# A change to a kernel

A Trainium2 kernel in raw Bass for eight cores. Each change is traced through the code before it is run; then its result is given, and at the end why.

## The inputs

From the reference program:

~~~python
D_MODEL = 1024
BATCH = 1
SEQ = 1024
DEPTH = 1
CHUNK = 64
N_META = 16
N_HEADS = 8
HEAD_DIM = 64
V_HEAD_DIM = 2 * HEAD_DIM
QK_COLS = N_HEADS * 2 * HEAD_DIM
ATTN_WIDTH = N_HEADS * V_HEAD_DIM
ROPE_DIMS = HEAD_DIM // 4
ROPE_THETA = 500000.0
Q_BLOCK = 128
NEG_INF = -1e30
CONV_WIDTH = D_MODEL
CONV_K = 31
SPLIT_IDX = [QK_COLS, 2 * QK_COLS, 2 * QK_COLS + ATTN_WIDTH,
             2 * QK_COLS + ATTN_WIDTH + 2 * CONV_WIDTH]
IN_COLS = 2 * QK_COLS + ATTN_WIDTH + 2 * CONV_WIDTH + 2 * D_MODEL
PEER_HEADS = 8
PEER_KEYS = 128
PEER_N = PEER_KEYS * PEER_KEYS
PEER_DKEY = 256
PEER_TOPK = 16
PEER_TOKEN_BLOCK = 128
LN_EPS = 1e-5
DEEPNORM_ALPHA = (2 * DEPTH) ** 0.25
DEEPNORM_BETA = (8 * DEPTH) ** -0.25
kernel_name = "hybrid_diffattn_conformer_peer_block"
~~~

The reference program's inputs, by name, type and shape, before any split over the cores:

~~~text
x: float32 [1, 1024, 1024]
meta: float32 [16, 1024]
ln_in_g: float32 [1024]
ln_in_b: float32 [1024]
w_in: float32 [1, 1024, 7168]
b_in: float32 [1, 7168]
lambda_q1: float32 [1, 64]
lambda_k1: float32 [1, 64]
lambda_q2: float32 [1, 64]
lambda_k2: float32 [1, 64]
subln_g: float32 [1, 128]
w_attn_proj: float32 [1, 1024, 1024]
dw_kernel: float32 [1, 31, 1024]
dw_bias: float32 [1, 1024]
conv_ln_g: float32 [1, 1024]
conv_ln_b: float32 [1, 1024]
w_conv_proj: float32 [1, 1024, 1024]
b_conv_proj: float32 [1, 1024]
w_out: float32 [1, 1024, 1024]
b_out: float32 [1, 1024]
ln1_g: float32 [1, 1024]
ln1_b: float32 [1, 1024]
peer_wq: float32 [1, 1024, 2048]
peer_subkeys: float32 [1, 8, 2, 128, 128]
peer_u: float32 [1, 16384, 1024]
peer_v: float32 [1, 16384, 1024]
ln2_g: float32 [1, 1024]
ln2_b: float32 [1, 1024]
~~~

## The kernel

This version passes the check below. Parts that the changes do not touch are left out, as marked.

~~~python
import math
import concourse.bass as bass
from concourse import mybir
F32 = mybir.dt.float32
F32R = mybir.dt.float32r
U32 = mybir.dt.uint32
ACT = mybir.ActivationFunctionType
ALU = mybir.AluOpType
AX = mybir.AxisListType
CORES = 8
P = 128
D = 1024
KD = D // P
T = 1024
M = 16
L = T + M
CHUNK = 64
HEADS = 8
HD = 64
ROT = HD // 8
TAPS = 31
PAD = TAPS - 1
K = 16
KEYS = 128
HALF = 4
TILES = T // P + 1
BANK = 512
LN_EPS = 1e-5
ALPHA = 2.0 ** 0.25
LAM_INIT = 0.8 - 0.6 * math.exp(0.0)
LOWEST = -3.0e38
O_LIMIT = 1.6e18
MASKED = -1e30
OWN = PAD
META = PAD + T
COLS = PAD + L
C_QKV = 0
C_GLU = C_QKV + 12
C_QKV2 = C_GLU + 16
C_FILL = C_QKV2 + 12
FILL_GROUPS = [("gate", 0), ("gate", 1), ("conv", 0), ("gate", 2), ("conv", 1), ("gate", 3)]
C_ATTN = C_FILL + 4 * len(FILL_GROUPS)
C_OUT = C_ATTN + 8
C_QUERY = C_OUT + 8
C_U = C_QUERY + 16
C_V = C_U + 128
CHUNKS = C_V + 128
UGROUPS = 32
SEARCH = 2
PICKS = 29
CANDS = 4 * K + (K - 4) * 4
BATCH = 4
BATCHES = P // BATCH
GATES = [32 + 13 * b // 5 for b in range(BATCHES)]
COEFS = 120
WHOLE = [C_ATTN + x for x in (0, 1, 4, 5)] + [C_OUT + x for x in (4, 5, 6, 7)] + list(range(C_U + SEARCH + 4, C_U + SEARCH + 29))
BATCHES = P // BATCH
RUNS = [0, C_ATTN, C_U, C_V]
SPOTS = [(0, 1, 2, 3, 10, 11, 12, 13, 14, 15), (0, 1, 2, 3, 10, 11, 12, 13, 14, 15, 18, 19, 20, 21),
         (0, 1, 2, 3, 10, 11, 12, 13, 14), (0, 1, 2, 3, 10, 11, 12, 13, 14, 16, 17)]
HIGHS = [(4, 5, 6, 7, 8, 9)] * 2 + [(4, 5, 6, 7, 8)] * 2
LENT = {16: C_V - 1, 17: C_V - 1, 18: C_FILL + 16, 19: C_FILL + 16, 20: C_FILL + 16, 21: C_FILL + 16}
SLOTS = 22
# ... lines 64 to 81 left out
class Chain:
    def __init__(self, eng, sem):
        self.eng, self.sem, self.n = eng, sem, 0
    def mark(self, ins):
        ins.then_inc(self.sem, 1)
        self.n += 1
        return self.n
    def then(self, ins):
        self.eng.wait_ge(self.sem, self.mark(ins))
def row(ap, n=P):
    return ap.rearrange("(o d) -> o d", o=1).to_broadcast([n, ap.shape[0]])
def tile_cols(t):
    if t == TILES - 1:
        return META, M
    return OWN + t * P, P
def encoder_block(nc, A, out):
    def sem(name):
        return nc.alloc_semaphore(name=name)
    base = 16512
    def place(name, shape, at, dt=F32):
        return nc.alloc_sbuf_tensor_at(name, shape, dt, offset=base + at)
    KB = 1024
    identity = place("identity", [P, P], 0)
    X = 512 + 64 * KB
    TAIL = X + 128 * KB
    HT = COLS * KD * 4
    KT = X + 2 * HT
    VA = KT + HALF * L * 4
# ... lines 110 to 113 left out
    W = VA + TILES * BANK * 4
    h_own = place("h_own", [P, D], W)
    UP = W + 4 * KB
    u_pad = place("u_pad", [P, KD, PAD + P], UP)
    YC = UP + KD * (PAD + P) * 4
    y_conv = place("y_conv", [P, KD, P], YC)
    MK = YC + 4 * KB
    kmask = place("kmask", [P, L], MK, F32R)
    PR = MK + L * 4
# ... lines 123 to 125 left out
    part_slot = [place(f"part{j}", [P, D], x, F32R) for j, x in enumerate(slot_at)]
    ring = Ring()
    WT = PR + 2 * L * 4
    wT = place("wT", [P, TILES, P], WT)
    QT = WT + TILES * P * 4
    qT = place("qT", [P, HALF, P], QT)
    o_all = place("o_all", [P, HEADS, P], QT + 2 * KB)
    SM = QT + 6 * KB + 64
    xin = place("xin", [P, 2, D], VA)
    xn = place("xn", [P, 2, D], VA + 8 * KB)
    ln_g = place("ln_g", [P, D], UP)
    ln_b = place("ln_b", [P, D], UP + 4 * KB)
    k_tok = place("k_tok", [P, 2, BANK], PR)
    rot = place("rot", [P, 4, 8, ROT], PR + 4 * KB)
    glu_t = place("glu_t", [P, 2, PAD + P], YC)
    glu_a = place("glu_a", [P, 2, PAD + P], YC + 1280)
    glu_parts = place("glu_parts", [P, 2, PAD + P], YC + 2560)
    prod = [place("prod0", [P, 4, P], PR + 5 * KB), place("prod1", [P, 4, P], QT + 4 * KB)]
    mask_raw = place("mask_raw", [P, L], QT + 2 * KB)
    qk_bias = place("qk_bias", [P, D], WT)
    def beside(name, r):
        return place(name, [P, BANK], (X + r * COLS * 4 + 640 + 31) // 32 * 32)
    tg = [beside(f"tg{g}", KD + g) for g in range(4)]
    cd = [beside(f"cd{f}", KD + 4 + f) for f in range(2)]
    v_bias = [beside(f"v_bias{f}", KD + 6 + f) for f in range(2)]
# ... lines 151 to 165 left out
    G = X + 64 * KB
# ... lines 167 to 197 left out
    at = SM
    def small(name, shape, dt=F32):
        nonlocal at
        n = 4
        for x in shape[1:]:
            n *= x
        h = place(name, shape, at, dt)
        at += (n + 31) // 32 * 32
        return h
# ... lines 207 to 217 left out
    lam = small("lam", [P, 6])
    sub_g = small("sub_g", [P, 2])
    stats = small("stats", [P, 2, 6])
    mv = small("mv", [P, 2, 2])
    std = small("std", [P, 2, 2])
    negmax = small("negmax", [P, 2])
    sums = small("sums", [P, 2, 2])
    rr = small("rr", [P, 2, 2])
    o_ms = small("o_ms", [P, 5, HEADS])
    iota = small("iota", [P, KEYS])
    eps = small("eps", [P, 1])
    ln_sum = small("ln_sum", [P, 2, 3])
    PS = nc.alloc_psum_tensor("ps", [P, 8, BANK], F32)
    raw_in = [sem(f"raw_in{j}") for j in range(SLOTS)]
    hi_made, lo_made, used = sem("hi_made"), sem("lo_made"), sem("used")
    first_in, rope_in, mask_in, param_in = sem("first_in"), sem("rope_in"), sem("mask_in"), sem("param_in")
    qkb_in, vb_in = sem("qkb_in"), sem("vb_in")
    x_first = [sem("x_first0"), sem("x_first1")]
    x_in = [sem("x_in0"), sem("x_in1")]
    x_used, ln_var, ln_std, ln_xn = sem("x_used"), sem("ln_var"), sem("ln_std"), sem("ln_xn")
    ln_tr, ln_hi, ln_lo = sem("ln_tr"), sem("ln_hi"), sem("ln_lo")
    chain, act_chain, eps_set = sem("chain"), sem("act_chain"), sem("eps_set")
    halved, mask_made, lam_sum, lam_exp = sem("halved"), sem("mask_made"), sem("lam_sum"), sem("lam_exp")
    glu_copied, glu_sum, glu_ev, u_done, u_masked = sem("glu_copied"), sem("glu_sum"), sem("glu_ev"), sem("u_done"), sem("u_masked")
    tap_done, conv_done = sem("tap_done"), sem("conv_done")
# ... lines 243 to 252 left out
    m_done, m_tr, m_hi, m_lo, m_late = (sem("m_" + x) for x in ("done", "tr", "hi", "lo", "late"))
    o_late = sem("o_late")
    ln1_in, r_var, r_std, h1_done = (sem(x) for x in ("ln1_in", "r_var", "r_std", "h1_done"))
    h_tr, h_hi, h_lo, h_all = (sem("h_" + x) for x in ("tr", "hi", "lo", "all"))
    sub_in = sem("sub_in")
    qy_ev, qy_tr, qy_tev, qy_s, qy_sev = (sem("qy_" + x) for x in ("ev", "tr", "tev", "s", "sev"))
    cv_found, cv_exp, picked, p_tr, p_ev = (sem(x) for x in ("cv_found", "cv_exp", "picked", "p_tr", "p_ev"))
    ge, g_mm, g_ev = (sem(x) for x in ("ge", "g_mm", "g_ev"))
    hot_dve, hot_act, hot_bare = (sem(x) for x in ("hot_dve", "hot_act", "hot_bare"))
    vt, cf_done, ch, cl = sem("vt"), sem("cf_done"), sem("ch"), sem("cl")
    ln2_in, f_first, f_var, f_std = (sem(x) for x in ("ln2_in", "f_first", "f_var", "f_std"))
    f_done, f_out = sem("f_done"), sem("f_out")
    ATTN_ORDER = (2, 3, 0, 1, 6, 7, 4, 5)
    OUT_ORDER = (0, 1, 4, 5, 2, 3, 6, 7)
    def chunk_source(i):
        if C_ATTN <= i < C_OUT:
            return A["weights"][C_ATTN + ATTN_ORDER[i - C_ATTN]]
        if C_OUT <= i < C_QUERY:
            return A["weights"][C_OUT + OUT_ORDER[i - C_OUT]]
        if i < C_U:
            return A["weights"][i]
        return A["u"][i - C_U] if i < C_V else A["v"][i - C_V]
    def hi(i):
        return part_slot[ring.hi[i]][:, :]
    def lo(i):
        return part_slot[ring.lo[i]][:, :]
    def raw(i):
        return raw_slot[ring.raw[i]][:, :]
    five = PS[:, 0:5, :].rearrange("p b c -> p (b c)")
    S = [five[:, 0:L], five[:, 5 * BANK - L:5 * BANK]]
    REST = L - 2 * BANK
    KEY_RUNS = [[(0, BANK), (BANK, BANK), (2 * BANK, REST)], [(REST, BANK), (REST + BANK, BANK), (0, REST)]]
    W_AT = [(5, j * P) for j in range(4)] + [(6, P + j * P) for j in range(3)] + [(5, 0), (5, P)]
    W_RUNS = [(0, 4), (4, 3), (7, 2)]
    AHEAD = (2, 2)
    FILL = 7
    def fill_bank(g):
        return FILL if g < len(FILL_GROUPS) - 1 else 4
    def glu_bank(x):
        return W_AT[0][0] if x % 4 == 1 else FILL
    def half_tiles(bank, f, n=P):
        return PS[:, bank, :].rearrange("p (k c) -> p k c", k=4)[:, :, 0:n]
    LN_ROWS = [P] * 8 + [PAD + M]
    def ln_cols(j):
        if j < TILES - 1:
            return [(0, P, OWN + j * P)]
        return [(0, PAD, 0), (PAD, M, META)]
    def meta_part(j, c0):
        return j == TILES - 1 and c0 == META
    def ln_bank(f):
        return 6 + f
    def scaled_by_act(b):
        return b % 3 != 2
    def batch_count(b):
        return len([x for x in range(b + 1) if scaled_by_act(x) == scaled_by_act(b)])
    def fused(x):
        return x % 8 in (3, 6)
    def taps_until(u):
        return 4 * u if u <= TILES else 4 * TILES + 5 * (u - TILES)
    def qkv_first(half):
        return C_QKV2 if half else C_QKV
    def qkv_done(eng, half, u):
        first = qkv_first(half)
        if u == 0:
            eng.wait_ge(used, first + 4)
        elif u == TILES:
            eng.wait_ge(used, first + 8)
        elif u == 2 * TILES:
            eng.wait_ge(used, first + 12)
        else:
            eng.wait_ge(pj, half * 16 + (u if u < TILES else u - 1))
    def unit_bank(u):
        return 5 if u == 2 * TILES else u % 4
    def unit_tile(u):
        return 0 if u == 0 else (u - 1) % TILES
    with nc.Block() as block:
        @block.sync
        def _(sp):
            sp.dma_start(xin[:, 0, :], A["x"][0]).then_inc(x_first[0], 16)
            for dst, src in ((ln_g[:, :], row(A["ln_in_g"])), (ln_b[:, :], row(A["ln_in_b"])),
                             (identity[:, :], A["identity"])):
                sp.dma_start(dst, src).then_inc(first_in, 16)
            in_values = min(i for i in range(CHUNKS) if ring.raw[i] >= 18)
            for i in range(CHUNKS):
                if i == in_values:
                    sp.wait_ge(at_o, HEADS)
                if ring.raw_before[i] is not None:
                    sp.wait_ge(used, ring.raw_before[i] + 1)
                sp.dma_start(raw(i), chunk_source(i)).then_inc(raw_in[ring.raw[i]], 16)
                if i == 1:
                    sp.dma_start(xin[:, 1, :], A["x"][1]).then_inc(x_first[1], 16)
            sp.wait_ge(vt, 8)
            sp.dma_start(ln2_g[:, :], row(A["ln2_g"])).then_inc(ln2_in, 16)
            sp.dma_start(ln2_b[:, :], row(A["ln2_b"])).then_inc(ln2_in, 16)
            for f in range(2):
                w = slice(f * BANK, f * BANK + BANK)
                sp.wait_ge(f_done, f + 1)
                sp.dma_start(out[:, w], final[:, w]).then_inc(f_out, 16)
            sp.wait_ge(f_out, 32)
        @block.gpsimd
        def _(pool):
            for dst, src in ((cos_t[:, :, :], A["rope_cos"]), (sin_t[:, :, :], A["rope_sin"])):
                pool.dma_start(dst, src).then_inc(rope_in, 16)
            for j in range(2, TILES):
                pool.wait_ge(x_used, j - 1)
                if j < TILES - 1:
                    pool.dma_start(xin[:, j % 2, :], A["x"][j]).then_inc(x_in[j % 2], 16)
                else:
                    pool.dma_start(xin[0:PAD + M, j % 2, :], A["halo_meta"]).then_inc(x_in[j % 2], 16)
                if j == 2:
                    pool.dma_start(qk_bias[:, :], row(A["qk_bias"][0])).then_inc(qkb_in, 16)
            for dst, src in ((mask_raw[:, :], A["kmask"]), (qsel_raw[:, :], A["qsel"])):
                pool.dma_start(dst, src).then_inc(mask_in, 16)
            for dst, src in ((chan[:, :, :], A["chan"]), (taps[:, :, :], A["taps"]), (hmask[:, :], A["hmask"]),
                             (lamv[:, 0, :], row(A["lambda_q1"])), (lamv[:, 1, :], row(A["lambda_k1"])),
                             (lamv[:, 2, :], row(A["lambda_q2"])), (lamv[:, 3, :], row(A["lambda_k2"])),
                             (sub_g[:, 0:1], A["subln_col"]), (iota[:, :], A["iota"])):
                pool.dma_start(dst, src).then_inc(param_in, 16)
            pool.wait_ge(at_o, HALF)
            pool.dma_start(qk_bias[:, :], row(A["qk_bias"][1])).then_inc(qkb_in, 16)
            pool.wait_ge(used, C_FILL)
            def bias_rows(dst, name, halves, count):
                for g, half_row in zip(halves, dst):
                    pool.dma_start(half_row[:, :], row(A[name][g * BANK:g * BANK + BANK])).then_inc(count, 16)
            bias_rows(tg, "gate_bias", range(4), tgb_in)
            for dst, name, count in ((cd, "b_conv_proj", cdb_in), (v_bias, "v_bias", vb_in), (out_bias, "b_out", ln1_in),
                                     (ln1_g, "ln1_g", ln1_in), (ln1_b, "ln1_b", ln1_in)):
                bias_rows(dst, name, range(2), count)
            pool.wait_ge(used, C_OUT + 6)
            pool.dma_start(sub[:, :, :], A["subkeys"]).then_inc(sub_in, 16)
        @block.tensor
        def _(pe):
            def three(dst, w_hi, w_lo, x_hi, x_lo, first, last):
                nc.tensor.matmul(dst, w_hi, x_hi, start=first, stop=False)
                nc.tensor.matmul(dst, w_hi, x_lo, start=False, stop=False)
                return nc.tensor.matmul(dst, w_lo, x_hi, start=False, stop=last)
            def project(dst, x_hi, x_lo, first_chunk, quarters=range(4), halves=None):
                for q in quarters:
                    c = first_chunk + q
                    if halves is not None and q % 2 == 0:
                        pe.wait_ge(halves, q // 2 + 1)
                    pe.wait_ge(lo_made, ring.made[c])
                    for e in range(2):
                        k = 2 * q + e
                        w = slice(e * BANK, e * BANK + BANK)
                        ins = three(dst, x_hi[:, k, :], x_lo[:, k, :], hi(c)[:, w], lo(c)[:, w], k == 0, k == KD - 1)
                    ins.then_inc(used, 1)
            def whole(dst, xs, c, first, last):
                pe.wait_ge(raw_in[ring.raw[c]], ring.landed[c])
                for e in range(2):
                    ins = nc.tensor.matmul(dst, xs[e], raw(c)[:, e * BANK:e * BANK + BANK], start=first and e == 0,
                                           stop=last and e == 1)
                ins.then_inc(used, 1)
            def turn_half(src, f, banks, done, count):
                pe.wait_ge(done, f + 1)
                for k in range(4):
                    ins = nc.tensor.transpose(PS[:, banks[f], k * P:k * P + P],
                                              src[:, (4 * f + k) * P:(4 * f + k + 1) * P], identity[:, :])
                ins.then_inc(count, 1)
            def turn(src, banks, count):
                for f in range(2):
                    for k in range(4):
                        ins = nc.tensor.transpose(PS[:, banks[f], k * P:k * P + P],
                                                  src[:, (4 * f + k) * P:(4 * f + k + 1) * P], identity[:, :])
                    ins.then_inc(count, 1)
            def turn_ln(j):
                n = LN_ROWS[j]
                src = h_own[:, :] if j == 0 else xn[:, j % 2, :]
                pe.wait_ge(ln_xn, j + 1)
                if j:
                    pe.wait_ge(ln_lo, 2 * j)
                for f in range(2):
                    for k in range(4):
                        ins = nc.tensor.transpose(PS[:, ln_bank(f), k * P:k * P + n],
                                                  src[0:n, (4 * f + k) * P:(4 * f + k + 1) * P], identity[0:n, 0:n])
                    ins.then_inc(ln_tr, 1)
            pe.wait_ge(first_in, 48)
            def glu_piece(x):
                n = PAD + P
                if x % 4 == 1:
                    if x > 1:
                        pe.wait_ge(at_wt, 3 * (x // 4))
                elif x:
                    pe.wait_ge(glu_copied, x - 1 if x % 4 == 2 else x)
                bank = glu_bank(x)
                c = C_GLU + x
                pe.wait_ge(lo_made, ring.made[c])
                both = PS[:, bank, 0:2 * n].rearrange("p (s t) -> p s t", s=2)
                for k in range(KD):
                    w = slice(k * P, k * P + P)
                    if k == KD - 1:
                        nc.tensor.matmul(PS[:, bank, 0:n], lo(c)[:, w], hT_hi[:, k, 0:n], start=False, stop=False)
                    ins = nc.tensor.matmul(both, hi(c)[:, w], hT[:, :, k, 0:n], start=k == 0, stop=k == KD - 1)
                    if k < KD - 1:
                        nc.tensor.matmul(PS[:, bank, 0:n], lo(c)[:, w], hT_hi[:, k, 0:n], start=False, stop=False)
                ins.then_inc(used, 1)
            own_hi, own_lo = (x[:, :, OWN:OWN + P] for x in (hT_hi, hT_lo))
            def branch_piece(x):
                g, q = divmod(x, 4)
                conv = FILL_GROUPS[g][0] == "conv"
                if g == len(FILL_GROUPS) - 1:
                    pe.wait_ge(at_ex, 4 * HALF)
                elif g and q == 0:
                    pe.wait_ge(ga_ev, g)
                if conv and q == 0:
                    pe.wait_ge(z_lo, 2)
                project(PS[:, fill_bank(g), :], zT_hi if conv else own_hi, zT_lo if conv else own_lo, C_FILL + 4 * g,
                        [q])
            def stacked(bank, k, w_hi, w_lo):
                both, high_rows = metaT[:, k, :], metaT[:, k, 0:M]
                if k == KD - 1:
                    nc.tensor.matmul(PS[0:M, bank, :], high_rows, w_lo, start=False, stop=False)
                ins = nc.tensor.matmul(PS[0:3 * M, bank, :], both, w_hi, start=k == 0, stop=k == KD - 1)
                if k < KD - 1:
                    ins = nc.tensor.matmul(PS[0:M, bank, :], high_rows, w_lo, start=False, stop=False)
                return ins
# ... lines 469 to 495 left out
            def turn_qk(half, u):
                _, n = tile_cols(unit_tile(u))
                pe.wait_ge(qk_rope, half * 10 + u + 1)
                if u >= 2:
                    pe.wait_ge(tk_ev, half * 10 + u - 1)
                for h in range(HALF):
                    ins = nc.tensor.transpose(PS[:, 4 + u % 2, h * P:h * P + n], k_tok[0:n, u % 2, h * P:h * P + P],
                                              identity[0:n, 0:n])
                ins.then_inc(tk, 1)
            def scores(half, h):
                g = half * HALF + h
                def run(m, i, at, last):
                    r = slice(m * HD, m * HD + HD)
                    c, n = KEY_RUNS[m][i]
                    if at == 0:
                        nc.tensor.matmul(S[m][:, c:c + n], qT[r, h, :], kT[r, h, c:c + n], start=True, stop=False)
                        return
                    ins = nc.tensor.matmul(S[m][:, c:c + n], qsel[r, :], kmask[r, c:c + n], start=False, stop=True)
                    if last is not None:
                        ins.then_inc(last, 1)
# ... lines 516 to 542 left out
            def sum_values(half, h):
                g = half * HALF + h
                for j in range(TILES):
                    if j == 0:
                        pe.wait_ge(at_wt, 3 * g + 2)
                    elif j == W_RUNS[2][0]:
                        pe.wait_ge(at_wt, 3 * g + 3)
                    n = P if j < TILES - 1 else M
                    ins = nc.tensor.matmul(PS[:, 6, 0:P], wT[0:n, j, :], v_sb[0:n, j, h * P:h * P + P],
                                           start=(j == 0), stop=(j == TILES - 1))
                ins.then_inc(at_o, 1)
# ... lines 554 to 614 left out
            def early(dst, x_hi, x_lo, first_chunk, first, last):
                for e in range(2):
                    c = first_chunk + e
                    pe.wait_ge(lo_made, ring.made[c])
                    for y in range(2):
                        k, w = 2 * e + y, slice(y * BANK, y * BANK + BANK)
                        ins = three(dst, x_hi[:, k, :], x_lo[:, k, :], hi(c)[:, w], lo(c)[:, w], first and k == 0,
                                    last and k == 3)
                    ins.then_inc(used, 1)
            def late(dst, x, first_chunk, first, last):
                for e in range(2):
                    whole(dst, [x[:, 2 * e + y, :] for y in range(2)], first_chunk + e, first and e == 0, last and e == 1)
# ... lines 627 to 643 left out
            def turn_query(g):
                pe.wait_ge(qy_ev, g + 1)
                if g >= 2:
                    pe.wait_ge(qy_tev, g - 1)
                for j in range(4):
                    ins = nc.tensor.transpose(PS[:, 2 + g % 2, j * P:j * P + P], q_tok[:, g % 2, j * P:j * P + P],
                                              identity[:, :])
                ins.then_inc(qy_tr, 1)
            def score_query(g):
                pe.wait_ge(qy_tev, g + 1)
                if g >= 2:
                    pe.wait_ge(qy_sev, g - 1)
                for j in range(4):
                    ins = nc.tensor.matmul(PS[:, 4 + g % 2, j * P:j * P + P], qyT[:, g % 2, j, :],
                                           sub[:, 4 * g + j, :], start=True, stop=True)
                ins.then_inc(qy_s, 1)
# ... lines 660 to 668 left out
            def gate_batch(b):
                pe.wait_ge(hot_act if scaled_by_act(b) else hot_dve, batch_count(b))
                if b >= 2:
                    pe.wait_ge(g_ev, b - 1)
                for x in range(BATCH):
                    ins = nc.tensor.matmul(PS[:, b % 2, x * P:x * P + P], hot2[:, b % 2, x, :], hot1[:, b % 2, x, :],
                                           start=True, stop=True)
                ins.then_inc(g_mm, 1)
            def turn_act(b):
                pe.wait_ge(ge, b + 1)
                if b == 0:
                    pe.wait_ge(p_ev, 1)
                if b >= 2:
                    pe.wait_ge(cf_done, b - 1)
                for j in range(4):
                    ins = nc.tensor.transpose(PS[:, 2 + b % 2, j * P:j * P + P],
                                              act_tab[:, (4 * b + j) * P:(4 * b + j + 1) * P], identity[:, :])
                ins.then_inc(vt, 1)
# ... lines 687 to 710 left out
            def second(i, f):
                b, j = divmod(i, 4)
                c = C_V + i
                pe.wait_ge(lo_made, ring.made[c])
                w = slice(f * BANK, f * BANK + BANK)
                return three(PS[:, 4 + f, :], c_hi[:, b % 2, j, :], c_lo[:, b % 2, j, :], hi(c)[:, w], lo(c)[:, w],
                             i == 0, i == KEYS - 1)
            for b in range(KEYS // 4):
                if 2 <= b + 1 < KEYS // 4:
                    turn_act(b + 1)
                pe.wait_ge(cl, b + 1)
                for i in range(4 * b, 4 * b + 4):
                    if i < KEYS - 2:
                        second(i, 0)
                        second(i, 1).then_inc(used, 1)
            second(KEYS - 2, 0)
            second(KEYS - 1, 0).then_inc(f_first, 1)
            for i in (KEYS - 2, KEYS - 1):
                second(i, 1).then_inc(used, 1)
        @block.scalar
        def _(act):
            made = 0
            def high(upto):
                nonlocal made
                for i in range(made, min(upto, CHUNKS)):
                    if i in WHOLE:
                        continue
                    act.wait_ge(raw_in[ring.raw[i]], ring.landed[i])
                    if ring.parts_before[i] is not None:
                        act.wait_ge(used, ring.parts_before[i] + 1)
                    nc.scalar.activation(hi(i), raw(i), ACT.Copy).then_inc(hi_made, 1)
                made = max(made, min(upto, CHUNKS))
            c = Chain(act, act_chain)
            def ln_moments(j):
                n, u = LN_ROWS[j], j % 2
                act.wait_ge(x_in[u], 16 * (j // 2))
                act.wait_ge(ln_tr, 2 * (j - 1))
                total, shift, square = (ln_sum[0:n, u, x:x + 1] for x in range(3))
                c.then(nc.scalar.activation(xn[0:n, u, :], xin[0:n, u, :], ACT.Identity, accum_out=total))
                nc.scalar.activation(mv[0:n, u, 0:1], total, ACT.Copy, scale=1.0 / D)
                c.then(nc.scalar.activation(shift, total, ACT.Copy, scale=-1.0 / D))
                c.then(nc.scalar.activation(xn[0:n, u, :], xin[0:n, u, :], ACT.Square, bias=shift, accum_out=square))
                nc.scalar.activation(std[0:n, u, 1:2], square, ACT.Sqrt, bias=eps[0:n, :],
                                     scale=1.0 / D).then_inc(ln_std, 1)
            def root(j):
                act.wait_ge(ln_var, j + 1)
                n, u = LN_ROWS[j], j % 2
                nc.scalar.activation(std[0:n, u, 1:2], std[0:n, u, 0:1], ACT.Sqrt).then_inc(ln_std, 1)
            def high_ln(j):
                for f in range(2):
                    act.wait_ge(ln_tr, 2 * j + f + 1)
                    for r0, n, c0 in ln_cols(j):
                        dst = metaT[:, 4 * f:4 * f + 4, 0:M] if meta_part(j, c0) else hT_hi[:, 4 * f:4 * f + 4, c0:c0 + n]
                        ins = nc.scalar.activation(dst, half_tiles(ln_bank(f), f)[:, :, r0:r0 + n], ACT.Copy)
                    ins.then_inc(ln_hi, 1)
            def high_turned(dst, banks, turned, count, scale=1.0, halves=range(2)):
                for f in halves:
                    act.wait_ge(turned, f + 1)
                    nc.scalar.activation(dst[:, 4 * f:4 * f + 4, :], half_tiles(banks[f], f), ACT.Copy,
                                         scale=scale).then_inc(count, 1)
            def glu_out(j):
                act.wait_ge(glu_sum, 2 * j + 1)
                nc.scalar.activation(glu_t[:, j % 2, :], glu_t[:, j % 2, :], ACT.Tanh,
                                     scale=0.5).then_inc(glu_ev, 1)
# ... lines 775 to 782 left out
                        act.wait_ge(conv_done, 2 * (k - 2) + q + 1)
                    for y in range(4):
                        j = 4 * q + y
                        src = u_pad[:, j, k:k + P]
                        if k == 0:
                            ins = nc.scalar.activation(y_conv[:, j, :], src, ACT.Identity, bias=chan[:, 2, j:j + 1],
                                                       scale=taps[:, j, 0:1])
                        else:
                            ins = nc.scalar.activation(prod[q][:, y, :], src, ACT.Copy, scale=taps[:, j, k:k + 1])
                    ins.then_inc(tap_done, 1)
                taken = max(taken, min(upto, 2 * TAPS))
            root(0)
            high(1)
            high_ln(0)
            high(2)
            root(1)
            high(4)
            act.wait_ge(eps_set, 1)
            ln_moments(2)
            def qk_copy(half, u):
                c0, n = tile_cols(unit_tile(u))
                act.wait_ge(tk, half * 10 + u + 1)
                src = half_tiles(4 + u % 2, 0, n)
                if u == 0:
                    nc.scalar.activation(qT[:, :, :], src, ACT.Copy, scale=HD ** -0.5).then_inc(tk_ev, 1)
                else:
                    nc.scalar.activation(kT[:, :, c0 - OWN:c0 - OWN + n], src, ACT.Copy).then_inc(tk_ev, 1)
            def v_copy(half, u):
                t = unit_tile(u)
                _, n = tile_cols(t)
                qkv_done(act, half, u)
                nc.scalar.activation(v_sb[0:n, t, :], PS[0:n, unit_bank(u), :],
                                     ACT.Copy).then_inc(v_meta if t == TILES - 1 else v_ev, 1)
            def exp_map(half, h, m):
                g = half * HALF + h
                if m == 0:
                    act.wait_ge(at_mx, 2 * g + 2)
                    act.wait_ge(at_mix, g)
                    if g >= 2:
                        act.wait_ge(at_rr, g - 1)
                else:
                    act.wait_ge(at_tr, 3 * g)
                nc.scalar.activation(prob[:, m, :], S[m], ACT.Exp, bias=negmax[:, m:m + 1],
                                     accum_out=sums[:, g % 2, m:m + 1]).then_inc(at_ex, 1)
            def weights_copy(g, runs):
                for b in runs:
                    j0, count = W_RUNS[b]
                    act.wait_ge(at_tr, 3 * g + b + 1)
                    bank, at = W_AT[j0]
                    full = count if b < 2 else count - 1
                    ins = nc.scalar.activation(wT[:, j0:j0 + full, :].rearrange("p j t -> p (j t)"),
                                               PS[:, bank, at:at + full * P], ACT.Copy)
                    if b == 2:
                        bank, at = W_AT[TILES - 1]
                        ins = nc.scalar.activation(wT[0:M, TILES - 1, :], PS[0:M, bank, at:at + P], ACT.Copy)
                    ins.then_inc(at_wt, 1)
            def gate_out(x):
                kind, g = FILL_GROUPS[x]
                if kind == "gate":
                    act.wait_ge(ga_ev, x + 1)
                    nc.scalar.activation(tg[g][:, :], tg[g][:, :], ACT.Tanh, scale=0.5).then_inc(ga_th, 1)
            def squares(f):
                act.wait_ge(o_biased, f + 1)
                nc.scalar.activation(o_sq[:, 1, :, :], o_all[:, f * HALF:f * HALF + HALF, :], ACT.Square,
                                     scale=2.0 ** -70).then_inc(o_small, 1)
            for half in range(2):
# ... lines 849 to 853 left out
                for u in range(2 * TILES + 1):
# ... lines 855 to 866 left out
                    if half == 1 and u == 2 * TILES:
                        for f in range(2):
                            act.wait_ge(y_tr, f + 1)
                            nc.scalar.activation(y_tok[:, f * BANK:f * BANK + BANK], PS[:, 6 + f, :],
                                                 ACT.Copy).then_inc(y_ev, 1)
                    if u >= 10:
                        v_copy(half, u)
                    if half:
                        tap_products(taps_until(u))
                    elif u == TILES + 2:
                        act.wait_ge(mask_in, 32)
                        nc.scalar.activation(kmask[:, :], mask_raw[:, :], ACT.Copy).then_inc(mask_made, 1)
                        nc.scalar.activation(qsel[:, :], qsel_raw[:, :], ACT.Copy).then_inc(mask_made, 1)
                if half == 0:
                    act.wait_ge(lam_sum, 1)
                    nc.scalar.activation(lam[:, 0:2], lam[:, 0:2], ACT.Exp).then_inc(lam_exp, 1)
                    act.wait_ge(halved, 1)
                else:
                    act.wait_ge(y_var, 1)
                    nc.scalar.activation(std[:, 0, 1:2], std[:, 0, 0:1], ACT.Sqrt).then_inc(y_std, 1)
                high(fill + 4)
                exp_map(half, 0, 0)
# ... lines 889 to 896 left out
                for h in range(HALF):
# ... lines 898 to 911 left out
                    elif h == 0:
                        act.wait_ge(used, C_FILL)
                        for f in range(2):
                            act.wait_ge(z_s, f + 1)
                            nc.scalar.activation(zT_hi[:, 4 * f:4 * f + 4, :], z[:, 4 * f:4 * f + 4, :],
                                                 ACT.Copy).then_inc(z_hi, 1)
                    elif h == 1:
                        squares(0)
                    if half:
                        gate_out(h)
                    act.wait_ge(at_o, g + 1)
                    nc.scalar.activation(o_all[:, g, :], PS[:, 6, 0:P], ACT.Copy, scale=rr[:, g % 2, 0:1]).then_inc(at_oev, 1)
            high(C_FILL + 22)
            squares(1)
# ... lines 926 to 931 left out
            act.wait_ge(o_tr, 2)
            nc.scalar.activation(oT_late[:, :, :], half_tiles(7, 1), ACT.Copy, scale=sub_g[:, 1:2]).then_inc(o_late, 1)
            high(C_ATTN + 4)
            gate_out(len(FILL_GROUPS) - 1)
# ... lines 936 to 938 left out
            act.wait_ge(m_tr, 2)
            nc.scalar.activation(mT_late[:, :, :], half_tiles(3, 1), ACT.Copy, scale=0.5).then_inc(m_late, 1)
            high(C_QUERY + 2)
            act.wait_ge(r_var, 1)
            nc.scalar.activation(std[:, 0, 1:2], std[:, 0, 0:1], ACT.Sqrt).then_inc(r_std, 1)
            high_turned(h1T_hi, (6, 7), h_tr, h_hi)
            def query_copy(g):
                act.wait_ge(used, C_QUERY + 4 * g + 4)
                if g >= 2:
                    act.wait_ge(qy_tr, g - 1)
                nc.scalar.activation(q_tok[:, g % 2, :], PS[:, g % 2, :], ACT.Copy).then_inc(qy_ev, 1)
            def turned_copy(g):
                act.wait_ge(qy_tr, g + 1)
                if g >= 2:
                    act.wait_ge(qy_s, g - 1)
                nc.scalar.activation(qyT[:, g % 2, :, :], half_tiles(2 + g % 2, 0), ACT.Copy).then_inc(qy_tev, 1)
            def score_copy(g):
                act.wait_ge(qy_s, g + 1)
                nc.scalar.activation(s[:, 4 * g:4 * g + 4, :], half_tiles(4 + g % 2, 0), ACT.Copy).then_inc(qy_sev, 1)
            for g in range(4):
                high(C_QUERY + 4 * g + 8)
                if g == 0:
                    act.wait_ge(h_lo, 2)
                    nc.scalar.activation(h1T[:, :, :], PS[:, 6:8, :].rearrange("p f (k t) -> p (f k) t", t=P),
                                         ACT.Copy).then_inc(h_all, 1)
                query_copy(g)
                if g >= 1:
# ... lines 966 to 968 left out
            def scale_hots(b):
                act.wait_ge(hot_bare, batch_count(b))
                for x in range(BATCH):
                    y = BATCH * b + x
                    ins = nc.scalar.activation(hot2[:, b % 2, x, :], hot2[:, b % 2, x, :], ACT.Copy,
                                               scale=picks[:, 2, y:y + 1])
                ins.then_inc(hot_act, 1)
            def gate_copy(b):
                act.wait_ge(g_mm, b + 1)
                t = BATCH * b
                nc.scalar.activation(gate_tab[:, :, t:t + BATCH], PS[:, b % 2, :].rearrange("p (t a) -> p a t", t=BATCH),
                                     ACT.Copy).then_inc(g_ev, 1)
            def high_coef(b):
                act.wait_ge(cf_done, b + 1)
                if b >= 2:
                    act.wait_ge(used, C_V + 4 * (b - 1))
                nc.scalar.activation(c_hi[:, b % 2, :, :], gate_tab[:, 4 * b:4 * b + 4, :], ACT.Copy).then_inc(ch, 1)
            for i in range(C_V - C_U):
                n, q = divmod(i, 4)
# ... lines 988 to 1000 left out
                elif i == PICKS:
                    act.wait_ge(p_tr, 1)
                    nc.scalar.activation(picks[:, :, :].rearrange("p j t -> p (j t)"), PS[:, 2, 0:3 * P],
                                         ACT.Copy).then_inc(p_ev, 1)
                elif i in (COEFS + 2, COEFS + 5):
                    high_coef((i - COEFS) // 4)
# ... lines 1007 to 1014 left out
            act.wait_ge(f_var, 1)
            nc.scalar.activation(std[:, 0, 1:2], std[:, 0, 0:1], ACT.Sqrt).then_inc(f_std, 1)
        @block.vector
        def _(dve):
            c = Chain(dve, chain)
            made = 0
            def low(upto):
                nonlocal made
                for i in range(made, min(upto, CHUNKS)):
                    if i in WHOLE:
                        continue
                    dve.wait_ge(hi_made, ring.made[i])
                    nc.vector.tensor_tensor(lo(i), raw(i), hi(i).bitcast(F32),
                                            ALU.subtract).then_inc(lo_made, 1)
                made = max(made, min(upto, CHUNKS))
            def moments(x, n, u, count):
                nc.vector.bn_stats(stats[0:n, 0, :], x[0:n, 0:BANK])
                c.then(nc.vector.bn_stats(stats[0:n, 1, :], x[0:n, BANK:D]))
                variance(n, u, count)
            def variance(n, u, count):
                c.then(nc.vector.bn_aggr(mv[0:n, u, :], stats[0:n, :, :].rearrange("p a b -> p (a b)")))
                nc.vector.tensor_scalar(std[0:n, u, 0:1], mv[0:n, u, 1:2], LN_EPS, None, ALU.add).then_inc(count, 1)
            def norm(j):
                n, u = LN_ROWS[j], j % 2
                dst = h_own[:, :] if j == 0 else xn[0:n, u, :]
                if j < 2:
                    dve.wait_ge(x_first[u], 16)
                    moments(xin[:, u, :], n, u, ln_var)
                    if j == 0:
                        dve.wait_ge(first_in, 48)
                else:
                    dve.wait_ge(ln_std, j + 1)
                nc.vector.scalar_tensor_tensor(dst, xin[0:n, u, :], mv[0:n, u, 0:1], ln_g[0:n, :], ALU.subtract,
                                               ALU.mult).then_inc(x_used, 1)
                dve.wait_ge(ln_std, j + 1)
                c.then(nc.vector.reciprocal(std[0:n, u, 1:2], std[0:n, u, 1:2]))
                dve.wait_ge(x_used, j + 1)
                nc.vector.scalar_tensor_tensor(dst, dst, std[0:n, u, 1:2], ln_b[0:n, :], ALU.mult,
                                               ALU.add).then_inc(ln_xn, 1)
            def low_ln(j):
                for f in range(2):
                    dve.wait_ge(ln_hi, 2 * j + f + 1)
                    for r0, n, c0 in ln_cols(j):
                        ks = slice(4 * f, 4 * f + 4)
                        src, dst = hT_hi[:, ks, c0:c0 + n], hT_lo[:, ks, c0:c0 + n]
                        if meta_part(j, c0):
                            src, dst = metaT[:, ks, 0:M], metaT[:, ks, 2 * M:3 * M]
                        ins = nc.vector.tensor_tensor(dst, half_tiles(ln_bank(f), f)[:, :, r0:r0 + n],
                                                      src.bitcast(F32), ALU.subtract)
                    ins.then_inc(ln_lo, 1)
            def low_turned(dst, high_part, banks, high_made, count, scale, halves=range(2)):
                for f in halves:
                    k = slice(4 * f, 4 * f + 4)
                    dve.wait_ge(high_made, f + 1)
                    nc.vector.scalar_tensor_tensor(dst[:, k, :], half_tiles(banks[f], f), scale,
                                                   high_part[:, k, :].bitcast(F32), ALU.mult,
                                                   ALU.subtract).then_inc(count, 1)
            def glu_add(x):
                j, value = divmod(x, 2)
# ... lines 1074 to 1084 left out
            def glu_mix(j):
                dve.wait_ge(glu_ev, j + 1)
                dve.wait_ge(glu_sum, 2 * j + 2)
                nc.vector.scalar_tensor_tensor(u_pad[:, j, :], glu_t[:, j % 2, :], 1.0, glu_a[:, j % 2, :], ALU.add,
                                               ALU.mult).then_inc(u_done, 1)
# ... lines 1090 to 1095 left out
                        dve.wait_ge(conv_done, 2 * (k - 2) + q + 1)
                    if fused(x):
                        for j in range(4 * q, 4 * q + 4):
                            ins = nc.vector.scalar_tensor_tensor(y_conv[:, j, :], u_pad[:, j, k:k + P],
                                                                 taps[:, j, k:k + 1], y_conv[:, j, :], ALU.mult,
                                                                 ALU.add)
                    else:
                        dve.wait_ge(tap_done, len([z for z in range(x + 1) if not fused(z)]))
                        y = y_conv[:, 4 * q:4 * q + 4, :]
                        ins = nc.vector.tensor_tensor(y, y, prod[q][:, :, :], ALU.add)
                    ins.then_inc(conv_done, 1)
                taken = max(taken, min(upto, 2 * TAPS))
            nc.vector.memset(eps[:, :], LN_EPS).then_inc(eps_set, 1)
            nc.vector.memset(metaT[:, :, M:2 * M].bitcast(F32), 0.0)
            norm(0)
            low(1)
            low_ln(0)
            low(2)
            norm(1)
            low(4)
            def qk_out(half, u):
                t = unit_tile(u)
                _, n = tile_cols(t)
                done = half * 10 + u
                qkv_done(dve, half, u)
# ... lines 1121 to 1139 left out
            def maxima(half, h):
                g = half * HALF + h
                dve.wait_ge(at_s, 2 * g + 2)
                for m in range(2):
                    nc.vector.tensor_reduce(negmax[:, m:m + 1], S[m], AX.X, ALU.max, negate=True).then_inc(at_mx, 1)
            def mix(half, h):
                g = half * HALF + h
                dve.wait_ge(at_ex, 2 * g + 2)
                if g >= 2:
                    dve.wait_ge(at_oev, g - 1)
                c.then(nc.vector.reciprocal(rr[:, g % 2, :], sums[:, g % 2, :]))
                nc.vector.scalar_tensor_tensor(rr[:, g % 2, 1:2], rr[:, g % 2, 1:2], sums[:, g % 2, 0:1], lam[:, 5:6],
                                               ALU.mult, ALU.mult).then_inc(at_rr, 1)
                dve.wait_ge(at_rr, g + 1)
                nc.vector.scalar_tensor_tensor(prob[:, 1, :], prob[:, 1, :], rr[:, g % 2, 1:2], prob[:, 0, :],
                                               ALU.mult, ALU.add).then_inc(at_mix, 1)
            def branch_add(x):
                kind, g = FILL_GROUPS[x]
                dst = tg[g] if kind == "gate" else cd[g]
                dve.wait_ge(tgb_in, 64)
                dve.wait_ge(cdb_in, 32)
                dve.wait_ge(used, C_FILL + 4 * x + 4)
                nc.vector.tensor_tensor(dst[:, :], PS[:, fill_bank(x), :], dst[:, :], ALU.add).then_inc(ga_ev, 1)
# ... lines 1163 to 1175 left out
            for half in range(2):
# ... lines 1177 to 1232 left out
                for h in range(HALF):
# ... lines 1234 to 1244 left out
                    if half == 1 and h == 0:
                        for f in range(2):
                            k = slice(4 * f, 4 * f + 4)
                            dve.wait_ge(z_hi, f + 1)
                            nc.vector.tensor_tensor(zT_lo[:, k, :], z[:, k, :], zT_hi[:, k, :].bitcast(F32),
                                                    ALU.subtract).then_inc(z_lo, 1)
                    if half == 1 and h == 1:
                        mean_squares(0)
# ... lines 1253 to 1327 left out
            low(C_QUERY + 20)
            def best_eight(vals, src, rows):
                for x in rows:
                    ins = nc.vector.max(vals[:, x, 0:8], src[:, x, :])
                c.then(ins)
            def index_and_drop(vals, idx, src, left, rows):
                for x in rows:
                    nc.vector.max_index(idx[:, x, 0:8], vals[:, x, 0:8], src[:, x, :])
                    ins = nc.vector.match_replace(left[:, x, :], vals[:, x, 0:8], src[:, x, :], LOWEST)
                c.then(ins)
            def next_eight(vals, left, rows):
                for x in rows:
                    ins = nc.vector.max(vals[:, x, 8:16], left[:, x, :])
                c.then(ins)
            def index_next(vals, idx, left, rows):
                for x in rows:
                    ins = nc.vector.max_index(idx[:, x, 8:16], vals[:, x, 8:16], left[:, x, :])
                c.then(ins)
            e4 = eq[:, :, :].rearrange("p (h k) a -> p h k a", h=HEADS)
            def search(x):
# ... lines 1348 to 1372 left out
                elif x == 21:
                    nc.vector.tensor_tensor(pick[:, 2, :, :], cv[:, :, :], cv[:, :, 0:1].to_broadcast([P, HEADS, K]),
                                            ALU.subtract).then_inc(cv_found, 1)
                    nc.vector.tensor_copy(at_pos[:, 0, :, :], ci[:, :, :])
                    nc.vector.tensor_scalar(cab[:, 0, :, :], ci[:, :, :], 4, None, ALU.logical_shift_right)
# ... lines 1378 to 1411 left out
                def ones(j):
                    return (iota[:, :].unsqueeze(1).to_broadcast([P, BATCH, KEYS]),
                            picks[:, j, t].unsqueeze(2).to_broadcast([P, BATCH, KEYS]), ALU.is_equal)
# ... lines 1415 to 1423 left out
            def coef(b):
                dve.wait_ge(vt, b + 1)
                g4 = gate_tab[:, 4 * b:4 * b + 4, :]
                nc.vector.tensor_tensor(g4, half_tiles(2 + b % 2, 0), g4, ALU.mult).then_inc(cf_done, 1)
            def low_coef(b):
                dve.wait_ge(ch, b + 1)
                nc.vector.tensor_tensor(c_lo[:, b % 2, :, :], gate_tab[:, 4 * b:4 * b + 4, :],
                                        c_hi[:, b % 2, :, :].bitcast(F32), ALU.subtract).then_inc(cl, 1)
# ... lines 1432 to 1479 left out
    def f(name):
        a = np.asarray(inputs[name])
        return a if name in ("x", "meta", "ln_in_g", "ln_in_b") else a[0]
    def moving(w):
        n = w.shape[1] // BANK
        return w.reshape(4, 2, P, n, BANK).transpose(3, 0, 2, 1, 4).reshape(n * 4, P, 2 * BANK)
    def stationary(w):
        n = w.shape[1] // P
        return w.reshape(KD, P, n, P).transpose(2, 1, 0, 3).reshape(n, P, KD * P)
    def col(v):
        return v.reshape(-1, P).T
# ... lines 1491 to 1532 left out
        before = flat[core * P - PAD:core * P] if core else np.concatenate([meta[:PAD - M], meta])
# ... lines 1534 to 1540 left out
        def rope(fn):
            return np.ascontiguousarray(fn(angles).astype(np.float32)[where].reshape(TILES, P, ROT).transpose(1, 0, 2))
# ... lines 1543 to 1548 left out
def kernel(**inputs):
# ... lines 1550 to 1554 left out
    args = {name: nc.dram_tensor(f"in_{name}", a.shape, mybir.dt.from_np(a.dtype), kind="ExternalInput").ap()
            for name, a in cores[0].items()}
    out = nc.dram_tensor("out", (P, D), F32, kind="ExternalOutput").ap()
# ... lines 1558 to 1562 left out
~~~

## The check

Each version is built for the chip and then run in the instruction-level simulator with its race detector on. The run must end, and the outputs must be finite and agree with the reference within bounds. A version can fail by a data race, a semaphore race, a deadlock, NaN or inf, wrong values, a read of memory that it has not written, or a refusal by the build. The simulator fills memory that was never written with NaN and refuses most reads of bytes that still belong to an earlier tile.

## Change 1, to the kernel above

~~~diff
--- before.py
+++ after.py
@@ -135,6 +135,7 @@
     xn = place("xn", [P, 2, D], VA + 8 * KB)
     ln_g = place("ln_g", [P, D], UP)
     ln_b = place("ln_b", [P, D], UP + 4 * KB)
+    ln_rows = [place("ln_g_row", [1, D], YC), place("ln_b_row", [1, D], MK)]
     k_tok = place("k_tok", [P, 2, BANK], PR)
     rot = place("rot", [P, 4, 8, ROT], PR + 4 * KB)
     glu_t = place("glu_t", [P, 2, PAD + P], YC)
@@ -227,6 +228,7 @@
     iota = small("iota", [P, KEYS])
     eps = small("eps", [P, 1])
     ln_sum = small("ln_sum", [P, 2, 3])
+    ones = small("ones", [1, P])
     PS = nc.alloc_psum_tensor("ps", [P, 8, BANK], F32)
     raw_in = [sem(f"raw_in{j}") for j in range(SLOTS)]
     hi_made, lo_made, used = sem("hi_made"), sem("lo_made"), sem("used")
@@ -262,6 +264,7 @@
     vt, cf_done, ch, cl = sem("vt"), sem("cf_done"), sem("ch"), sem("cl")
     ln2_in, f_first, f_var, f_std = (sem(x) for x in ("ln2_in", "f_first", "f_var", "f_std"))
     f_done, f_out = sem("f_done"), sem("f_out")
+    ones_set, rows_in, rows_spread, rows_copied = (sem(x) for x in ("ones_set", "rows_in", "rows_spread", "rows_copied"))
     ATTN_ORDER = (2, 3, 0, 1, 6, 7, 4, 5)
     OUT_ORDER = (0, 1, 4, 5, 2, 3, 6, 7)
     def chunk_source(i):
@@ -301,6 +304,8 @@
         return j == TILES - 1 and c0 == META
     def ln_bank(f):
         return 6 + f
+    def spread(i):
+        return PS[:, 2 + 2 * i:4 + 2 * i, :].rearrange("p b c -> p (b c)")
     def scaled_by_act(b):
         return b % 3 != 2
     def batch_count(b):
@@ -329,9 +334,6 @@
         @block.sync
         def _(sp):
             sp.dma_start(xin[:, 0, :], A["x"][0]).then_inc(x_first[0], 16)
-            for dst, src in ((ln_g[:, :], row(A["ln_in_g"])), (ln_b[:, :], row(A["ln_in_b"])),
-                             (identity[:, :], A["identity"])):
-                sp.dma_start(dst, src).then_inc(first_in, 16)
             in_values = min(i for i in range(CHUNKS) if ring.raw[i] >= 18)
             for i in range(CHUNKS):
                 if i == in_values:
@@ -426,7 +428,16 @@
                         ins = nc.tensor.transpose(PS[:, ln_bank(f), k * P:k * P + n],
                                                   src[0:n, (4 * f + k) * P:(4 * f + k + 1) * P], identity[0:n, 0:n])
                     ins.then_inc(ln_tr, 1)
-            pe.wait_ge(first_in, 48)
+            def spread_rows():
+                pe.wait_ge(ones_set, 1)
+                for i in range(2):
+                    pe.wait_ge(rows_in, 16 * (i + 1))
+                    for f in range(2):
+                        ins = nc.tensor.matmul(spread(i)[:, f * BANK:f * BANK + BANK], ones[:, :],
+                                               ln_rows[i][:, f * BANK:f * BANK + BANK], start=True, stop=True)
+                    ins.then_inc(rows_spread, 1)
+            spread_rows()
+            pe.wait_ge(first_in, 16)
             def glu_piece(x):
                 n = PAD + P
                 if x % 4 == 1:
@@ -729,6 +740,9 @@
                 second(i, 1).then_inc(used, 1)
         @block.scalar
         def _(act):
+            for dst, src in zip(ln_rows, ("ln_in_g", "ln_in_b")):
+                act.dma_start(dst[:, :], row(A[src], 1)).then_inc(rows_in, 16)
+            act.dma_start(identity[:, :], A["identity"]).then_inc(first_in, 16)
             made = 0
             def high(upto):
                 nonlocal made
@@ -792,7 +806,11 @@
                     ins.then_inc(tap_done, 1)
                 taken = max(taken, min(upto, 2 * TAPS))
             root(0)
+            act.wait_ge(x_used, 1)
+            nc.scalar.activation(ln_g[:, :], spread(0), ACT.Copy).then_inc(rows_copied, 1)
             high(1)
+            act.wait_ge(ln_xn, 1)
+            nc.scalar.activation(ln_b[:, :], spread(1), ACT.Copy).then_inc(rows_copied, 1)
             high_ln(0)
             high(2)
             root(1)
@@ -1041,15 +1059,20 @@
                     dve.wait_ge(x_first[u], 16)
                     moments(xin[:, u, :], n, u, ln_var)
                     if j == 0:
-                        dve.wait_ge(first_in, 48)
+                        dve.wait_ge(rows_spread, 1)
+                    else:
+                        dve.wait_ge(rows_copied, 2)
                 else:
                     dve.wait_ge(ln_std, j + 1)
-                nc.vector.scalar_tensor_tensor(dst, xin[0:n, u, :], mv[0:n, u, 0:1], ln_g[0:n, :], ALU.subtract,
+                nc.vector.scalar_tensor_tensor(dst, xin[0:n, u, :], mv[0:n, u, 0:1],
+                                               spread(0) if j == 0 else ln_g[0:n, :], ALU.subtract,
                                                ALU.mult).then_inc(x_used, 1)
                 dve.wait_ge(ln_std, j + 1)
                 c.then(nc.vector.reciprocal(std[0:n, u, 1:2], std[0:n, u, 1:2]))
                 dve.wait_ge(x_used, j + 1)
-                nc.vector.scalar_tensor_tensor(dst, dst, std[0:n, u, 1:2], ln_b[0:n, :], ALU.mult,
+                if j == 0:
+                    dve.wait_ge(rows_spread, 2)
+                nc.vector.scalar_tensor_tensor(dst, dst, std[0:n, u, 1:2], spread(1) if j == 0 else ln_b[0:n, :], ALU.mult,
                                                ALU.add).then_inc(ln_xn, 1)
             def low_ln(j):
                 for f in range(2):
@@ -1105,6 +1128,7 @@
                         ins = nc.vector.tensor_tensor(y, y, prod[q][:, :, :], ALU.add)
                     ins.then_inc(conv_done, 1)
                 taken = max(taken, min(upto, 2 * TAPS))
+            nc.vector.memset(ones[:, :], 1.0).then_inc(ones_set, 1)
             nc.vector.memset(eps[:, :], LN_EPS).then_inc(eps_set, 1)
             nc.vector.memset(metaT[:, :, M:2 * M].bitcast(F32), 0.0)
             norm(0)
~~~

### Trace

1. The diff, hunk by hunk.
 - Layout: `ln_rows` adds two [1, 1024] fp32 tensors at `YC` and `MK`.
 - Small tensors: `ones` [1, 128] fp32.
 - Semaphores: `ones_set`, `rows_in`, `rows_spread`, `rows_copied`.
 - Helper: `spread(i)` names PSUM banks 2,3 for i=0 and 4,5 for i=1.
 - SP: three DMAs on `first_in` go (two broadcast rows and the identity).
 - PE: `spread_rows()` adds four matmuls; the `first_in` wait falls from 48 to 16.
 - ACT: two row DMAs on `rows_in`, the identity DMA on `first_in`, and two copies from PSUM to `ln_g` and `ln_b`.
 - DVE: `norm(0)` takes gain and bias from PSUM after `rows_spread`; `norm(1)` waits `rows_copied` 2; a memset writes `ones`.

2. Bytes of the new rows. `u_pad` is 8 * 158 * 4 = 5056 bytes, so `YC` = `UP` + 5056 and `MK` = `YC` + 4096 = `UP` + 9152. `ln_b` covers `UP` + 4096 to `UP` + 8192. On partition 0, `ln_g_row` covers `UP` + 5056 to `UP` + 9152 and so overlaps `ln_b`. Does the copy into `ln_b` destroy a row still being read? The copy follows `act.wait_ge(ln_xn, 1)`. That increment comes from the second operation of `norm(0)`, which waits `rows_spread` 2, and PE raises that after all four matmuls. The read of `ln_g_row` precedes the overwrite. `ln_b_row` starts at `UP` + 9152 and overlaps neither `ln_g` nor `ln_b`. Later users of these places, such as `glu_t` and `kmask`, come after `norm(1)`. The offsets of `part_slot` come from `slot_at`, which is left out, so nothing is claimed there.

3. Operands of the matmuls. `ones` is [1, 128], `ln_rows[i][:, 0:512]` is [1, 512], and the output is 128 x 512 fp32, exactly one bank. K is 1 and both inputs start at partition 0. Each matmul has `start=True, stop=True`, one per bank, so no group clears another. The product is 1.0 times the row value, finite and broadcast to all partitions. `ones` is written by a memset that increments `ones_set`, and PE waits for 1. These are legal and initialised.

4. The waits on `rows_in`. The ACT queue runs:
 `act.dma_start(dst[:, :], row(A[src], 1)).then_inc(rows_in, 16)`
 twice, once for `ln_g_row` and once for `ln_b_row`, with no wait between. PE then runs `pe.wait_ge(rows_in, 16 * (i + 1))`. At i=0 the threshold is 16 and at i=1 it is 32. Can 16 be reached without the first DMA having landed?

 The Trainium skill's page on DMA, bandwidth and descriptors says that the 16 increments count engines which finish independently, that completion is not FIFO per issuing engine, and that with two DMAs in flight on one semaphore a wait for the first can be filled by early completions of the second. It also states that on HWDGE only the k engines in use post their increments when data lands, while the sequencer writes the remaining 16 - k at once. An ACT DMA is HWDGE.

 Take any k below 16: each DMA contributes 16 - k at once. With k = 1 per transfer, the value reaches 15 + 15 = 30 before either row has landed. With k = 16, a schedule with 8 increments from each DMA meets 16 with both incomplete. So the wait at 16 can be met by increments of the second DMA.

5. Is there another wait that orders the first row? Before the i=0 matmul PE has only `pe.wait_ge(ones_set, 1)`, a DVE memset that knows nothing of the DMA. ACT does not wait between its two `dma_start` calls; the identity DMA follows them on a different semaphore. So the read of `ln_rows[0]` by the first two matmuls hangs on the ambiguous threshold alone. The wait at 32 is the total of both and is sound, but it comes after those reads.

6. Comparison with other multi-DMA semaphores in the printed code. `first_in` formerly collected three DMAs and was awaited at 48, the total. `mask_in` collects two and is awaited at 32. `f_out` is awaited at 32. `x_first` and `x_in` are split by slot, and `qkb_in` issues its second DMA only after `pool.wait_ge(at_o, HALF)`. The new threshold differs: it asks for a part of a total while both contributors are in flight.

7. `first_in` at 16. Only the identity DMA increments it now, so 16 is its full count. PE waits for it before the first transpose. `norm(0)` no longer waits on it, and DVE reads no identity there. This closes.

8. PSUM banks 2 to 5 between DVE and ACT. DVE reads `spread(0)` in its first operation, which raises `x_used` to 1. ACT reads `spread(0)` only after `act.wait_ge(x_used, 1)`. DVE then reads `spread(1)` in banks 4,5 while ACT may read banks 2,3: different banks. ACT reads `spread(1)` after `ln_xn` 1. Each DVE operation has one PSUM input, the other tensor input being `xin` or `h_own` in SBUF, which fits the limit of one PSUM tensor input.

9. Later PE writes to those banks. `turn_ln` uses banks 6 and 7. `unit_bank(u)` gives banks 0 and 1 for u = 0 and 1, tile 0 both times. Bank 2 belongs to u = 2, tile 1. Tile 1 needs `turn_ln(1)`, which waits `ln_xn` 2; `norm(1)` raises that only after `dve.wait_ge(rows_copied, 2)`. The ACT reads are therefore complete before tile 1 is available. Part of `qkv_unit` is left out, but this dependence on tile 1's data holds for bank 2. `turn_qk` into bank 4 waits `qk_rope`, produced in `qk_out`, whose printed place follows `norm(1)` on DVE.

10. Progress. ACT: `root(0)` needs `ln_var` 1, which DVE raises before waiting on `rows_spread`. The `ln_g` copy needs `x_used` 1, obtained after `rows_spread` 1 from PE. `ln_std` 1 has already been issued by `root(0)`, so `ln_xn` 1 follows. `high(1)` needs chunk 0 only. DVE's `low(1)` and `low_ln(0)` need ACT work placed in the same order, and `norm(1)` needs both copies, which stand before `high_ln(0)`. No cycle is found. `norm(2)` and later tiles read `ln_g` and `ln_b` on DVE after that wait.

11. Weighing. The PSUM hand-overs, the overlap at `YC`, the new operands and the progress of the engines close. What does not close is `rows_in`: two unordered DMAs raise it and PE waits for 16, which either can help to fill. The stale read of `ln_g_row` would be its consequence, but the ambiguous wait is the fault itself and is met at the first instruction of `spread_rows()` that waits on a DMA. The forecast is a semaphore race reported on `rows_in`; it would be missed only if the detector took the two DMAs of one queue as completing in order.

Verdict before the run: it fails with a semaphore race (chance of passing: 10 in 100).

### Result

The version failed with a semaphore race.

~~~text
SemaphoreRace: PE (I-961) waits for semaphore $236 rows_in >= 16, which can be met by Activation (I-5598) (incremented it to 16) and also by Activation (I-5599) (incremented it to 32): on hardware the wait may pass after either.
~~~

## Trying a fix

Step 4 found it: the PE wait for `rows_in` >= 16 is the one at i=0, and Activation I-5598 and I-5599 are the gain and bias row DMAs, unordered between themselves. One semaphore per row keeps the early start that waiting for 32 would lose.

~~~diff
--- before.py
+++ after.py
@@ -265,5 +265,6 @@
     ln2_in, f_first, f_var, f_std = (sem(x) for x in ("ln2_in", "f_first", "f_var", "f_std"))
     f_done, f_out = sem("f_done"), sem("f_out")
-    ones_set, rows_in, rows_spread, rows_copied = (sem(x) for x in ("ones_set", "rows_in", "rows_spread", "rows_copied"))
+    ones_set, rows_spread, rows_copied = (sem(x) for x in ("ones_set", "rows_spread", "rows_copied"))
+    rows_in = [sem("rows_in0"), sem("rows_in1")]
     ATTN_ORDER = (2, 3, 0, 1, 6, 7, 4, 5)
     OUT_ORDER = (0, 1, 4, 5, 2, 3, 6, 7)
@@ -432,5 +433,5 @@
                 pe.wait_ge(ones_set, 1)
                 for i in range(2):
-                    pe.wait_ge(rows_in, 16 * (i + 1))
+                    pe.wait_ge(rows_in[i], 16)
                     for f in range(2):
                         ins = nc.tensor.matmul(spread(i)[:, f * BANK:f * BANK + BANK], ones[:, :],
@@ -741,6 +742,6 @@
         @block.scalar
         def _(act):
-            for dst, src in zip(ln_rows, ("ln_in_g", "ln_in_b")):
-                act.dma_start(dst[:, :], row(A[src], 1)).then_inc(rows_in, 16)
+            for dst, src, count in zip(ln_rows, ("ln_in_g", "ln_in_b"), rows_in):
+                act.dma_start(dst[:, :], row(A[src], 1)).then_inc(count, 16)
             act.dma_start(identity[:, :], A["identity"]).then_inc(first_in, 16)
             made = 0
~~~

Each row semaphore now has one producer and is awaited at its full 16, so neither DMA can fill the other's count. The patch needs one more semaphore, against the 256 on the core, of which some are reserved, with `rows_in` at $236. A race over the bytes at `YC` or `MK` with a left-out slot, or over PSUM banks 2 to 5, could have been hidden, but the printed waits order the known users. A pass is likely. Chance of passing: 88 in 100.

The patched version passed the check.

The run confirms that one semaphore per row, each awaited at its full 16, removes the race in the simulator; the patched version was not run on a chip. The patch cures the fault and adds no order: the first row's matmuls still need not wait for the second row. It gives up one more semaphore and no part of the change. The printed code shows no other place with this slip.

## Why change 1 failed

A wait for part of a total identifies no single DMA while several unordered ones raise the semaphore; the rule is the one that step 4 takes from the Trainium skill. Before the change, PE and `norm(0)` both waited for the total, `first_in` at 48.

On a chip, PE could read `ln_rows[0]` before it landed and spread wrong gains into `norm(0)` and `ln_g` (not run).

The trace in hindsight. Steps 4 and 5 decided it. One statement is false, and the verdict does not rest on it: step 9 says that part of `qkv_unit` is left out, but no line of it is printed. Recounted: `u_pad` 8 * 158 * 4 = 5056, `MK` at `UP` + 9152, and 15 + 15 = 30 for k = 1 all hold. The patched version keeps the overlap at `YC`, the PSUM hand-overs and the queue order, so its pass settles what steps 2, 8, 9 and 10 ask of them for the simulator only. Step 9 leaned on that unprinted `qkv_unit` and on `qk_out`, which is printed only in part, and it passed over bank 5, where `glu_piece(1)` writes. That piece waits for `lo_made` of chunk 13, and DVE's first printed calls stop at `low(4)`, which follows `norm(1)` and so the wait for `rows_copied` 2. Step 2 left the `slot_at` offsets open.

To carry over. When a change puts several DMAs on one semaphore and a wait asks for less than their total while they are in flight, check that each increment the wait does not count is ordered after the wait or after the increments that it counts. If neither holds, that threshold does not identify the earlier transfer.
